# A change to a kernel

A Trainium2 kernel in raw Bass. Each change is traced through the code before it is run; then its result is given, and at the end why.

## The inputs

From the reference program:

~~~python
D_MODEL = 1024
BATCH = 1
SEQ = 256
DEPTH = 1
CONV_CH = 512
CONV_WIDTH = 31
N_HEADS = 8
N_KV_HEADS = 2
HEAD_DIM = 64
WINDOW = 128
ATTN_BLOCK = 128
N_GROUPS = 4
EXPERTS_PER_GROUP = 8
N_EXPERTS = N_GROUPS * EXPERTS_PER_GROUP
EXPERT_TOP_K = 2
D_FF_EXPERT = 512
MOE_BLOCK = 128
NORM_EPS = 1e-6
Q_DIM = N_HEADS * HEAD_DIM
KV_DIM = N_KV_HEADS * HEAD_DIM
IN_COLS = 2 * CONV_CH + Q_DIM + 2 * KV_DIM + 2 * D_MODEL
GRID_W = 64
CTX_LEN = 256
EPS = 1e-6
AXIS_ROPE_DIM = HEAD_DIM // 2
ROPE_THETA = 10000.0
Q_BLOCK = 128
HY_DIM = D_MODEL // 2
HY_ORDER = 2
HY_SHORT = 3
HY_EMB_BANDS = 16
HY_EMB_DIM = 1 + 2 * HY_EMB_BANDS
HY_FFN = 64
HY_FAST_DECAY = 0.3
HY_SLOW_DECAY = 1.5
HY_TARGET = 1e-2
Q_DIM_2 = N_HEADS * HEAD_DIM
KV_DIM_2 = N_KV_HEADS * HEAD_DIM
HY_COLS = (HY_ORDER + 1) * HY_DIM
GATE_COLS = 2 * D_MODEL
IN_COLS_2 = Q_DIM_2 + 2 * KV_DIM_2 + HY_COLS + GATE_COLS
PEER_HEADS = 8
PEER_N_KEYS = 128
PEER_N_EXPERTS = PEER_N_KEYS * PEER_N_KEYS
PEER_DK = 256
def setup_inputs(seed=0):
    out = dict(first_inputs(seed))
    for name, value in second_inputs(seed + 1).items():
        if name != "x":
            out[name + "_2"] = value
    return out
def setup_inputs(seed=0):
    import zlib
    import numpy as np
    out = dict(_drawn_inputs(seed))
    spreads = {}
    factors = {'g_mix': 2.696,
     'ln_conv_b': 3.033,
     'sinks': 3.08,
     'b_group': 4.952,
     'b_expert': 3.096,
     'norm_mix_g_2': 5.067,
     'norm_ffn_g_2': 23.96,
     'q_norm_g_2': 23.706,
     'k_norm_g_2': 27.862,
     'hy_conv_b_2': 4.854,
     'hf_b1_2': 5.451,
     'hf_b2_2': 5.047,
     'hf_b3_2': 3.728,
     'hf_freq_2': 8.0,
     'final_norm_g_2': 7.849,
     'b_dw': 3.029,
     'ln_conv_g': 4.182}
    for name, (base, spread) in spreads.items():
        noise = np.random.default_rng([zlib.crc32(name.encode()), seed]).standard_normal(out[name].shape)
        drawn = base * np.exp(spread * noise) if base else spread * noise
        out[name] = __import__('jax').numpy.asarray(drawn.astype(out[name].dtype))
    for name, factor in factors.items():
        out[name] = (out[name] * factor).astype(out[name].dtype)
    return out
~~~

## The kernel

This version passes the check below. Parts that the changes do not touch are left out, as marked.

~~~python
from contextlib import ExitStack
import numpy as np
import concourse.bass as bass
from concourse import mybir
P = 128
F32 = mybir.dt.float32
I32 = mybir.dt.int32
U32 = mybir.dt.uint32
ALU = mybir.AluOpType
ACT = mybir.ActivationFunctionType
AX = mybir.AxisListType
T = 256
NT = T // P
D = 1024
KD = D // P
CH = 512
KC = CH // P
TAPS = 31
HEADS, KV, HD = 8, 2, 64
# ... lines 20 to 25 left out
SLOTS = 6
PIECE = 4096
STEPS = EXPERTS // 2
MAXSTEPS = (EXPERTS + EXTRA) // 2
PH, PKEYS, PTOP = 8, 128, 16
PICKS = PH * PTOP
ROWBUFS = 24
# ... lines 33 to 36 left out
EPS = 1e-6
# ... lines 38 to 72 left out
def build(nc, A, out):
    ctx = ExitStack()
    with ctx:
        def sb(name, shape, dt=F32):
            return ctx.enter_context(nc.sbuf_tensor(name, shape, dt))
        def sem(name):
            return ctx.enter_context(nc.semaphore(name))
        psum = ctx.enter_context(nc.psum_tensor("psum", [P, 8, 512], F32))
        ring = sb("ring", [P, SLOTS, PIECE])
        resid = sb("resid", [P, NT, D])
        scratch = sb("scratch", [P, NT, D])
        tok2 = sb("tok2", [P, NT, D])
        actT = sb("actT", [P, KD, T])
        spec = sb("spec", [P, 2, 2, NT, CH])
        dft = sb("dft", [P, 2, NT, T])
        idft = sb("idft", [P, 2 * NT, T])
        arena1 = sb("arena1", [P, 4224])
# ... lines 90 to 95 left out
        ones = sb("ones", [P, P])
        before = sb("before", [P, P])
# ... lines 98 to 100 left out
        colsA = sb("colsA", [P, 104])
# ... lines 102 to 106 left out
        scT = sb("scT", [P, KD, 2])
# ... lines 108 to 112 left out
        epscol = sb("epscol", [P, 1])
# ... lines 114 to 127 left out
        mtmp = {"a": arena1[:, 0:1024].rearrange("p (b c) -> p b c", b=2), "b": arena2[:, 1024:2048].rearrange("p (b c) -> p b c", b=2)}
        normjunk = arena1[:, 0:2 * D].rearrange("p (a d) -> p a d", d=D)
        qjunk = qT[:, :, :].rearrange("p c t -> p (c t)").unsqueeze(1).to_broadcast([P, NT, D])
        mergedT = tok2[:, :, :].rearrange("p a (c t) -> p (a c) t", t=T)
        filt = spec[:, :, :, :, :].rearrange("p o m a c -> p a (o m) c")
        decay = tok2[:, :, :].rearrange("p a (m c) -> p a m c", m=2)
        fsmall = arena2[0:64, 0:2048].rearrange("p (a t) -> p a t", t=T)
        feat = arena2[0:33, 2048:2304]
        w1s = arena2[0:33, 2304:2368]
        w23 = arena2[0:64, 2368:2496].rearrange("p (a n) -> p a n", a=2)
# ... lines 138 to 144 stand in the diff
        prm = kflat[:, 0:384].rearrange("p (a t) -> p a t", t=P)
        prmD = kflat[0:4, 384:448]
# ... lines 147 to 149 left out
        yrow = tok2[0:BOTH, 0, :]
        xT = arena1[:, 0:KD * BOTH].rearrange("p (k c) -> p k c", k=KD)
        hidT = arena1[:, 1024:1024 + 4 * BOTH].rearrange("p (k c) -> p k c", k=4)
        silu = arena1[0:BOTH, 1536:2048]
        hrow = arena1[0:BOTH, 2048:2560]
# ... lines 155 to 178 left out
        gbias = scratch[0:1, :, :].rearrange("p a (b n) -> p (a b) n", n=512)
# ... lines 180 to 182 left out
        cand = spec[:, 1, :, :, :].rearrange("p a b c -> p (a b c)")
# ... lines 184 to 187 left out
        top_v = qflat[:, 0:512].rearrange("p (t c k) -> p t c k", t=NT, k=PTOP)
        top_i = qflat[:, 512:1024].bitcast(U32).rearrange("p (t c k) -> p t c k", t=NT, k=PTOP)
        top_f = kflat[:, 0:512].rearrange("p (t c k) -> p t c k", t=NT, k=PTOP)
        best = kflat[:, 512:768].rearrange("p (t h k) -> p t h k", t=NT, k=PTOP)
        where = kflat[:, 768:1024].bitcast(U32).rearrange("p (t n) -> p t n", t=NT)
        wi = vflat[:, 0:256].bitcast(U32).rearrange("p (t n) -> p t n", t=NT)
        wf = vflat[:, 256:512].rearrange("p (t n) -> p t n", t=NT)
        dots = aflat[:, 0:256].rearrange("p (t n) -> p t n", t=NT)
# ... lines 196 to 216 stand in the diff
        def on_vector(j, i):
            return j == LAST and i % 2 == 1
        def sums_to(j, i):
            return GROUP * j + (i // 2 if j == LAST else i) + 1
        def row_reader(n):
            table, j = TURNS[n // GROUP]
            i = n % GROUP
            if table == "u":
                return "dotted", GROUP * j + i + 1
            if on_vector(j, i):
                return "added", i // 2 + 1
            return "summed", sums_to(j, i)
        gate_rows = nc.dram_tensor("gate_rows", (1, 2 * D), F32, kind="Internal").ap()
        bank_full = [sem(f"bank_full{b}") for b in range(8)]
        bank_read = [sem(f"bank_read{b}") for b in range(8)]
        piece_in = [sem(f"piece_in{s}") for s in range(SLOTS)]
        piece2_in = [sem(f"piece2_in{s}") for s in range(SLOTS)]
# ... lines 234 to 242 stand in the diff
            if name not in events:
                events[name] = sem(name)
            return events[name]
        def kpiece(w, c0, n=512):
            return w[:, c0:c0 + n].rearrange("(k p) n -> p k n", p=P)
        w_in, w_in2, ada = A["w_in"][0], A["w_in_2"][0], A["ada_w_2"][0]
        ada_groups = ((0, 1, 2, 3), (6, 7, 8, 9), (4, 5, 10, 11))
        GATE_ROWS = 2
        g0 = 3 * CH + 2 * KV * HD
        ada_of = [[(f"ada{j}", kpiece(ada, 512 * j)) for j in js] for js in ada_groups]
        pieces = [("wa", kpiece(w_in, 0)), ("wg", kpiece(w_in, CH)), ("wq", kpiece(w_in, 2 * CH)),
                  ("wkv", kpiece(w_in, 3 * CH, 2 * KV * HD)), ("filt4", A["hf_w4_2"][0]),
                  ("g00", kpiece(w_in, g0)), ("g01", kpiece(w_in, g0 + 512)),
                  ("o0", A["w_conv_out"][0].rearrange("(k p) n -> p k n", p=P))]
        pieces += ada_of[0] + ada_of[1]
# ... lines 258 to 264 stand in the diff
        g2 = h0 + 3 * CH
        pieces2 = [("q", kpiece(w_in2, 0)), ("kv", kpiece(w_in2, CH, 2 * KV * HD)),
                   ("hy0", kpiece(w_in2, h0)), ("hy1", kpiece(w_in2, h0 + CH)), ("hy2", kpiece(w_in2, h0 + 2 * CH)),
                   ("room", None),
                   ("o0", A["w_attn_out_2"][0].rearrange("(k p) n -> p k n", p=P)),
                   ("g00", kpiece(w_in2, g2)), ("g01", kpiece(w_in2, g2 + 512)),
                   ("o1", A["w_hy_out_2"][0].rearrange("(k p) n -> p k n", p=P)),
                   ("g10", kpiece(w_in2, g2 + D)), ("g11", kpiece(w_in2, g2 + D + 512)),
                   ("wo0", kpiece(A["w_out_2"][0], 0)), ("wo1", kpiece(A["w_out_2"][0], 512)),
                   ("keys", None),
                   ("pq0", kpiece(A["peer_wq_2"][0], 0)), ("pq1", kpiece(A["peer_wq_2"][0], 512)),
                   ("pq2", kpiece(A["peer_wq_2"][0], 1024)), ("pq3", kpiece(A["peer_wq_2"][0], 1536))]
        room = [n for n, _ in pieces2].index("room") % SLOTS
        place2 = {n: (i % SLOTS, i // SLOTS + 1 - (i % SLOTS == room and i >= SLOTS)) for i, (n, _) in enumerate(pieces2)}
        def view(slot, src):
            k, n = src.shape[1], src.shape[2]
            return ring[:, slot, 0:k * n].rearrange("p (k n) -> p k n", k=k)
        def pview(places, name, n=512):
# ... lines 283 to 289 stand in the diff
                a = sum(w for _, w in stat_cols.values())
                assert a + n <= 384
                stat_cols[name] = (a, n)
            a, w = stat_cols[name]
            assert w == n
            return st[:, a:a + n]
        def rep_(ap, axis, shape):
            return ap.unsqueeze(axis).to_broadcast(shape)
        groups = {}
        def full(eng, name):
            b, n = groups[name]
            eng.wait_ge(bank_full[b], n)
            return psum[:, b, :]
        def emptied(eng, name):
            b, n = groups[name]
            eng.wait_ge(bank_read[b], n)
        block = ctx.enter_context(nc.Block())
        @block.tensor
        def _(pe):
            fills = [0] * 8
            turns = {}
            everyday = [tuple(range(8))]
            def bank(name, among=None):
                among = among or everyday[-1]
                turns[among] = turns.get(among, 0) + 1
                b = among[turns[among] % len(among)]
                if fills[b]:
                    pe.wait_ge(bank_read[b], fills[b])
                fills[b] += 1
                groups[name] = (b, fills[b])
                return b
            def mm(o, lhsT, rhs, k, n):
                return nc.tensor.matmul(o, lhsT, rhs, start=(k == 0), stop=(k == n - 1))
# ... lines 323 to 350 left out
            def landed(places, name):
                s, n = places[name]
                pe.wait_ge((piece_in if places is place1 else piece2_in)[s], 16 * n)
            pe.wait_ge(const_in, 16 * N_CONST)
            for t in range(NT):
                half_T("xn", scratch, "xn_ready", t)
            pe.wait_ge(prm_in, 16 * N_PRM)
# ... lines 358 to 418 left out
            def gate_unit(pl, tag, br, i):
                landed(pl, f"g{br}{i // 2}")
                wg = pview(pl, f"g{br}{i // 2}")
                b = bank(f"{tag}g{br}{i}")
                for c in range(2):
                    m = (2 * (i % 2) + c) * P
                    for k in range(KD):
                        last = mm(psum[:, b, c * T:(c + 1) * T], wg[:, k, m:m + P], actT[:, k, :], k, KD)
                last.then_inc(bank_full[b], 1)
            def out_unit(pl, tag, br, src, i):
                wo = ring[:, pl[f"o{br}"][0], :].rearrange("p (k n) -> p k n", k=KC)
                b = bank(f"{tag}o{br}{i}")
                for c in range(2):
                    m = (2 * i + c) * P
                    for k in range(KC):
                        last = mm(psum[:, b, c * T:(c + 1) * T], wo[:, k, m:m + P], src[:, k, :], k, KC)
                last.then_inc(bank_full[b], 1)
            def ada_rows(p):
# ... lines 437 to 461 stand in the diff
                b = bank(f"yt{t}")
# ... lines 463 to 469 stand in the diff
                b = bank(f"yb{g}")
                for c in range(2):
                    for t in range(NT):
# ... lines 473 to 480 stand in the diff
                emptied(pe, f"yb{g}")
            for i in range(4):
                out_unit(place1, "a", 0, yactT, i)
# ... lines 484 to 488 left out
            emptied(pe, "wq0")
            emptied(pe, "wq1")
# ... lines 491 to 505 left out
            ada_rows(1)
            gate_unit(place1, "a", 1, 0)
# ... lines 508 to 514 stand in the diff
                if h % 2 == 0:
                    bank(f"pv{h // 2}")
                b = groups[f"pv{h // 2}"][0]
                g = (h // 4) * HD
                s = pTbuf[:, h % 4, :]
                mm(psum[r, b, 0:P], vtok[:, 0, g:g + HD], s[:, 0:P], 0, 1)
                mm(psum[r, b, P:T], vtok[:, 0, g:g + HD], s[:, P:2 * P], 0, 2)
                last = mm(psum[r, b, P:T], vtok[:, 1, g:g + HD], s[:, 2 * P:3 * P], 1, 2)
                if h % 2:
# ... lines 524 to 529 stand in the diff
                    b = bank(f"pt{h}")
# ... lines 531 to 536 stand in the diff
            def merge(pl, tag, branches, only=(0, 1)):
                for br in only:
                    src, need = branches[br]
                    landed(pl, f"o{br}")
                    wo = ring[:, pl[f"o{br}"][0], :].rearrange("p (k n) -> p k n", k=KC)
                    for half in range(2):
                        landed(pl, f"g{br}{half}")
                        wg = pview(pl, f"g{br}{half}")
# ... lines 545 to 576 left out
            pe.wait_ge(ev("amerged"), 1)
# ... lines 578 to 594 left out
            mm(psum[:, b, 0:32], before[:, :], asg[:, 0, :], 0, 1)
            mm(psum[:, b, 32:64], ones[:, :], asg[:, 0, :], 0, 2)
# ... lines 597 to 606 stand in the diff
                    last = mm(psum[:, b, 0:256], actT[:, k, t * P:(t + 1) * P], w[:, k, :], k, KD)
                last.then_inc(bank_full[b], 1)
            for b in range(8):
                pe.wait_ge(bank_read[b], fills[b])
            def rows_T(c0, c1):
                for c in range(c0, c1):
                    for t in range(NT):
                        last = mm(psum[:, c // 4, (c % 4) * BOTH:(c % 4 + 1) * BOTH], xcols[:, t, c, :], pairx[:, t, :], t, NT)
# ... lines 615 to 621 left out
            def landed_both(slots, i):
                for h in range(2):
                    pe.wait_ge(piece_in[slots + h], 16 * i + 16 * (base_use[slots + h] + 1))
# ... lines 625 to 820 left out
            def sum_rows(j):
                t = j // 4
                if j % 4 == 0:
                    for n in range(2):
                        bank(f"acc{t}{n}", (4 + 2 * t + n,))
                for i in range(GROUP):
                    if on_vector(j, i):
                        continue
                    b, use = row_place("v", j, i)
                    pe.wait_ge(ev(f"row_in{b}"), 16 * use)
                    pe.wait_ge(ev("diag_ready"), sums_to(j, i))
# ... lines 832 to 838 stand in the diff
                sum_rows(j)
        @block.sync
        def _(sp):
# ... lines 842 to 847 stand in the diff
            for nm, n in rows_A:
                sp.dma_start(prm[r:r + n, 0, :], A[nm][0].rearrange("(r c) -> r c", c=P)).then_inc(prm_in, 16)
                r += n
            sp.dma_start(prm[r:r + 36, 0, :], A["hy_conv_w_2"][0].rearrange("j (r c) -> (j r) c", c=P)).then_inc(prm_in, 16)
            r += 36
            sp.dma_start(prm[r:r + 12, 0, :], A["hy_conv_b_2"][0].rearrange("(r c) -> r c", c=P)).then_inc(prm_in, 16)
            r += 12
            sp.dma_start(prm[r:r + 8, 0, :], A["hy_skip_2"][0].rearrange("j (r c) -> (j r) c", c=P)).then_inc(prm_in, 16)
            assert r + 8 == 100
            sp.dma_start(prm[0:124, 1, :], A["w_dw"][0, :, 0, :].rearrange("j (r c) -> (j r) c", c=P)).then_inc(prm_in, 16)
            sp.dma_start(prm[0:48, 2, :], A["ada_b_2"][0].rearrange("(r c) -> r c", c=P)).then_inc(prm_in, 16)
            for i, nm in enumerate(("hf_b1_2", "hf_b2_2", "hf_b3_2", "hf_freq_2")):
# ... lines 860 to 863 left out
            sp.dma_start(w1s, A["hf_w1_2"][0]).then_inc(ev("filt_in"), 16)
# ... lines 865 to 877 stand in the diff
                dst = ring[0:64, s, 0:2048] if nm == "filt4" else view(s, src)
                sp.dma_start(dst, src).then_inc(piece_in[s], 16)
                if nm == "filt4":
                    for dstt, cn in ((before, "c_before"), (rel, "c_rel"), (iota, "c_iota")):
                        sp.dma_start(dstt[:, :], A[cn]).then_inc(ev("tables_in"), 16)
                    sp.dma_start(tok2[:, :, :], A["c_decay"].rearrange("p a m c -> p a (m c)")).then_inc(dec_in, 16)
                if nm == "wkv":
                    filled("xn11")
                    for a, c0 in ((0, 2 * D), (1, 5 * D)):
                        sp.dma_start(scratch[0:1, a, :], A["ada_b_2"][:, c0:c0 + D]).then_inc(ev("gbias_in"), 16)
                if nm == "wq":
                    sp.dma_start(dft[:, :, :, :], A["c_dft"]).then_inc(ev("tables_in"), 16)
                    sp.dma_start(idft[:, :, :], A["c_idft"]).then_inc(ev("tables_in"), 16)
                    sp.dma_start(rope[:, :, :, :], A["c_rope"]).then_inc(ev("tables_in"), 16)
                if nm == "wo0":
                    filled("pt7")
                    sp.dma_start(ctxr, A["ctx_2"][0].rearrange("(t p) d -> p t d", p=P)).then_inc(ctx_in, 16)
            def expert_piece(s, e):
                h, j = s % 2, s // 2
                w = (A["w_gate"], A["w_up"], A["w_down"])[j][0]
                src = w[e, :, :] if isinstance(e, int) else w[bass.ds(e, 1), :, :].rearrange("e k n -> (e k) n")
# ... lines 899 to 908 stand in the diff
            def expert_step(i, experts):
# ... lines 910 to 922 left out
            for i, (nm, src) in enumerate(pieces2):
# ... lines 924 to 930 left out
                if nm == "keys":
                    kp = ring[:, s, 0:2048].rearrange("p (a h d) -> p a h d", a=2, d=P)
                    for half, knm in enumerate(("peer_keys1_2", "peer_keys2_2")):
                        sp.dma_start(kp[:, half, :, :], A[knm][0].rearrange("h n d -> n h d")).then_inc(
                            (ev("keys1_in"), piece2_in[s])[half], 16)
                    continue
                sp.dma_start(view(s, src), src).then_inc(piece2_in[s], 16)
                if nm == "q":
                    sp.wait_ge(ev("amerged"), 1)
                    sp.dma_start(gfrow, A["g_final"].rearrange("(a n) -> a n", a=1).to_broadcast([P, D])).then_inc(ev("gf_in"), 16)
                if nm == "g11":
                    filled("pw3")
# ... lines 943 to 949 stand in the diff
                sp.wait_ge(ev("final_ready"), t + 1)
                sp.dma_start(out[0, t * P:(t + 1) * P, :], resid[:, t, :]).then_inc(ev("out_sent"), 16)
# ... lines 952 to 966 stand in the diff
                tab = A["peer_u_2" if table == "u" else "peer_v_2"][0]
# ... lines 968 to 980 stand in the diff
        def _(act):
            counts = {}
            def a(ins, name=None):
                s = ev(name) if name else act_step
                counts[s.name] = counts.get(s.name, 0) + 1
                ins.then_inc(s, 1)
                act.wait_ge(s, counts[s.name])
            def last(ins, name):
                b, n = groups[name]
                ins.then_inc(bank_read[b], 1)
                act.wait_ge(bank_read[b], n)
            def squares(tag, src, ready=None, junk=scratch):
                for t in range(NT):
                    if ready:
                        act.wait_ge(ev(ready), t + 1)
                    if tag == "xn":
                        act.wait_ge(ev(f"x_in{t}"), 16)
                    a(nc.scalar.activation(junk[:, t, :], src[:, t, :], ACT.Square, accum_out=stat(f"{tag}_ss")[:, t:t + 1]))
                    a(nc.scalar.activation(stat(f"{tag}_sd")[:, t:t + 1], stat(f"{tag}_ss")[:, t:t + 1], ACT.Sqrt, bias=epscol[:, 0:1], scale=1.0 / D), f"{tag}_sd")
            def take_T(name, scale, bias=None):
                for g in range(4):
                    ps = full(act, f"{name}{g}")
                    for c in range(2):
                        k = 2 * g + c
                        kw = {} if bias is None else {"bias": bias[:, k:k + 1]}
                        ins = nc.scalar.activation(actT[:, k, :], ps[:, c * T:(c + 1) * T], ACT.Identity, scale=scale[:, k:k + 1], **kw)
                    last(ins, f"{name}{g}")
            def half_out(name, t, scale, bias=None):
                ps = full(act, f"{name}{t}0")
                for c in range(4):
                    kw = {} if bias is None else {"bias": bias[:, c:c + 1]}
                    ins = nc.scalar.activation(actT[:, c, t * P:(t + 1) * P], ps[:, c * P:(c + 1) * P], ACT.Identity, scale=scale[:, c:c + 1], **kw)
# ... lines 1013 to 1021 stand in the diff
                act.wait_ge(ev("sine_arg"), i + 1)
                a(nc.scalar.activation(fsmall[:, 2 * i, :], fsmall[:, 2 * i + 1, :], ACT.Sin), "sine_done")
# ... lines 1024 to 1036 left out
            ps = full(act, "k1")
            for g in range(KV):
                for half in range(2):
                    ins = nc.scalar.activation(kdup[half * HD:(half + 1) * HD, g, 0:T], ps[g * HD:(g + 1) * HD, 0:T], ACT.Copy)
            last(ins, "k1")
            copy_out("v1", vtok[:, 0:2, :].rearrange("p t c -> p (t c)"), 256)
            def gate_out(br, i):
# ... lines 1044 to 1068 stand in the diff
                ps = full(act, f"s0{par}").rearrange("p (i k) -> p i k", i=4)
                dst = prob1[:, 0, :, 0:P].rearrange("p (i r) k -> p r i k", r=2)[:, par, :, :]
                last(nc.scalar.activation(dst, ps, ACT.Copy, scale=HD ** -0.5), f"s0{par}")
            for par in range(2):
                for pr in range(2):
                    ps = full(act, f"s1{par}{pr}").rearrange("p (i k) -> p i k", i=2)
                    dst = prob1[:, 1, 4 * pr:4 * pr + 4, :].rearrange("p (i r) k -> p r i k", r=2)[:, par, :, :]
                    last(nc.scalar.activation(dst, ps, ACT.Copy, scale=HD ** -0.5), f"s1{par}{pr}")
            ada_out(1)
            def gate_of(tag, j):
                br, i = j // 4, j % 4
                if j >= 2:
                    emptied(act, f"{tag}o{(j - 2) // 4}{(j - 2) % 4}")
                copy_out(f"{tag}g{br}{i}", sgate[tag][:, j % 2, :], func=ACT.Sigmoid)
            for t in range(NT):
                act.wait_ge(ev("p1_shift"), t + 1)
                w = P * (t + 1)
                a(nc.scalar.activation(prob1[:, t, :, 0:w], prob1[:, t, :, 0:w], ACT.Exp))
                a(nc.scalar.activation(stat("p1_es", 16)[:, 8 * t:8 * t + 8], stat("p1_sm", 16)[:, 8 * t:8 * t + 8], ACT.Exp), "p1_exp")
# ... lines 1088 to 1103 stand in the diff
                act.wait_ge(ev(ready), t + 1)
                a(nc.scalar.activation(junk[:, t, :], src[:, t, :], ACT.Square, accum_out=stat(f"{tag}_ss")[:, t:t + 1]))
                a(nc.scalar.activation(stat(f"{tag}_sd")[:, t:t + 1], stat(f"{tag}_ss")[:, t:t + 1], ACT.Sqrt, bias=epscol[:, 0:1], scale=1.0 / D), f"{tag}_sd")
            square("rn", resid, "ah_ready", 0)
            half_out("rn", 0, xgain)
            square("rn", resid, "ah_ready", 1)
            half_out("rn", 1, xgain)
            take_T("cx", modsc[:, 1, :], mod[:, 0:KD, 1])
            for t in range(NT):
                ps = full(act, f"ckv{t}")
                nc.scalar.activation(kvt[:, t * T:t * T + P], ps[:, 0:P], ACT.Copy)
                last(nc.scalar.activation(vtok[:, 2 + t, :], ps[:, P:2 * P], ACT.Copy), f"ckv{t}")
# ... lines 1116 to 1119 left out
            act.wait_ge(ev("rt_top"), 1)
            for t in range(NT):
                a(nc.scalar.activation(stat("rt_e1")[:, t:t + 1], rt[:, 144 + 8 * t + 1:144 + 8 * t + 2], ACT.Exp, bias=stat("rt_nv")[:, t:t + 1]), "rt_e1")
            act.wait_ge(ev("ck_ss"), 1)
            a(nc.scalar.activation(stat("ck_sd", 4), stat("ck_ss", 4), ACT.Sqrt, bias=epscol[:, 0:1], scale=1.0 / HD), "ck_sd")
            act.wait_ge(ev("trips_ready"), 1)
            n_iter = act.value_load(trips[0:1, 0:1], min_val=STEPS, max_val=MAXSTEPS)
            with act.Fori(0, n_iter) as i:
                act.wait_ge(ev("gate_full"), i + 1)
                nc.scalar.activation(silu, psum[0:BOTH, 3, :], ACT.Silu).then_inc(ev("silu_ready"), 1)
                act.wait_ge(ev("hidT_full"), i + 1)
                nc.scalar.activation(hidT.rearrange("p k c -> p (k c)"), psum[:, 2, 0:4 * BOTH], ACT.Copy).then_inc(ev("hidT_ready"), 1)
                act.wait_ge(ev("pairT_full"), i + 1)
                nc.scalar.activation(pairT, psum[:, 7, 0:T], ACT.Copy).then_inc(ev("pairT_ready"), 1)
                act.wait_ge(ev("down_full0"), i + 1)
                nc.scalar.activation(yrow[:, 0:512], psum[0:BOTH, 5, :], ACT.Copy).then_inc(ev("y_ready0"), 1)
            a(nc.scalar.activation(stat("warm", 1), epscol[:, 0:1], ACT.Sqrt))
# ... lines 1137 to 1220 left out
            def diagonals(j):
                act.wait_ge(ev("weights_ready"), j + 1)
                for i in range(GROUP):
# ... lines 1224 to 1228 left out
                    nc.scalar.activation(diag[:, i, :], ident[:, :], ACT.Identity, scale=gates[:, j // 4, k:k + 1]).then_inc(ev("diag_ready"), 1)
# ... lines 1230 to 1245 left out
        def _(dve):
            counts = {}
            V = nc.vector
            def v(ins, name=None):
                s = ev(name) if name else dve_step
                counts[s.name] = counts.get(s.name, 0) + 1
                ins.then_inc(s, 1)
                dve.wait_ge(s, counts[s.name])
            def v_pair(ins):
                counts[dve_step.name] = counts.get(dve_step.name, 0) + 1
                ins.then_inc(dve_step, 1)
# ... lines 1257 to 1259 left out
            def last(ins, name):
                b, n = groups[name]
                ins.then_inc(bank_read[b], 1)
# ... lines 1263 to 1272 left out
            def half_out(name, t, scale, bias=None):
                ps = full(dve, f"{name}{t}1")
                for c in range(4):
                    k = 4 + c
                    o, i = actT[:, k, t * P:(t + 1) * P], ps[:, c * P:(c + 1) * P]
                    if bias is None:
                        ins = V.tensor_scalar(o, i, scale[:, k:k + 1], None, ALU.mult)
                    else:
                        ins = V.tensor_scalar(o, i, scale[:, k:k + 1], bias[:, k:k + 1], ALU.mult, ALU.add)
# ... lines 1282 to 1291 stand in the diff
            C1 = 6.28125
            C2 = 2 * np.pi - C1
            MAGIC = 12582912.0
            for i in range(3):
                x, n = fsmall[:, 2 * i + 1, :], fsmall[:, 6, :]
                ps = full(dve, f"f{i}")
# ... lines 1298 to 1303 left out
            def keys_dup(name, c0, done=None):
                ps = full(dve, name)
                for g in range(KV):
                    for half in range(2):
                        ins = V.tensor_copy(kdup[half * HD:(half + 1) * HD, g, c0:c0 + T], ps[g * HD:(g + 1) * HD, 0:T])
# ... lines 1309 to 1312 left out
            def conv_half(hf):
# ... lines 1314 to 1319 left out
                for j in range(TAPS):
                    for c in range(2 * hf, 2 * hf + 2):
# ... lines 1322 to 1324 left out
                        if j == 0:
                            V.tensor_scalar(yT[:, c, :], vpad[:, c, 0:T], w, colsA[:, 8 + c:9 + c], ALU.mult, ALU.add).then_inc(ev("tap"), 1)
# ... lines 1327 to 1493 left out
            sums = rt[:, 640:896].rearrange("p (r n) -> p r n", r=2)
# ... lines 1495 to 1671 left out
            def hy_gate(o, g):
                src = (zs[:, 0:4, :], y1T)[o]
                gate = (zs[:, 4:8, :], zs[:, 8:12, :])[o]
                ps = full(dve, f"I{o}{g}")
                for c in range(2):
                    k = 2 * g + c
                    ins = V.scalar_tensor_tensor(prod[:, k * T:(k + 1) * T], src[:, k, :], colsA[:, 92 + 4 * o + k:93 + 4 * o + k],
# ... lines 1679 to 1728 left out
            def best_of(t, g):
                emptied(dve, f"ks{t}{g}")
# ... lines 1731 to 1737 stand in the diff
                top16(sums)
                v_done()
            def rows_of_table(t, g):
                n = 2 * PTOP
# ... lines 1742 to 1744 left out
                for half, op, arg in halves:
                    v_pair(V.tensor_scalar(wi[:, half, ns], where[:, t, ns], arg, None, op))
# ... lines 1747 to 1765 left out
            def picks_of(j):
# ... lines 1767 to 1769 left out
                b3 = best[:, t, 2 * g:2 * g + 2, :]
                v(V.tensor_tensor(gates_of(j), b3, b3[:, :, 0:1].to_broadcast([P, 2, PTOP]), ALU.subtract), "best_shift")
            def dots_of(j):
                t = j // 4
                x = psum[:, 2 * t:2 * t + 2, :].rearrange("p b c -> p (b c)")
                if j % 4 == 0:
                    for n in range(2):
                        full(dve, f"xp{t}{n}")
                for i in range(GROUP):
# ... lines 1779 to 1785 stand in the diff
                dve.wait_ge(ev("dotted"), GROUP * (j + 1))
                v(V.tensor_copy(stat("dummy", 1), epscol[:, 0:1]), "dots_ready")
            def weigh(j):
# ... lines 1789 to 1792 left out
                v(V.tensor_tensor(g3, g3, rep_(stat("gsum"), 2, [P, 2, PTOP]), ALU.mult))
# ... lines 1794 to 1796 left out
            def add_rows(j):
                acc = scratch[:, 0, :]
                for i in range(GROUP):
                    if not on_vector(j, i):
                        continue
                    b, use = row_place("v", j, i)
                    k = GROUP * (j % 4) + i
# ... lines 1804 to 1812 stand in the diff
                dve.wait_ge(ev("summed"), sums_to(4 * t + 3, GROUP - 1))
                acc = psum[:, 4 + 2 * t:6 + 2 * t, :].rearrange("p b c -> p (b c)")
                o = scratch[:, 0, :]
                if t == 1:
                    v(V.tensor_tensor(o, o, acc, ALU.add))
                    v(V.tensor_tensor(o, o, g2row, ALU.mult))
                else:
                    v(V.tensor_tensor(o, g2row, acc, ALU.mult))
                v(V.tensor_tensor(resid[:, t, :], resid[:, t, :], o, ALU.add), "x3_ready")
# ... lines 1822 to 1863 left out
~~~

## The check

Each version is built for the chip and then run in the instruction-level simulator with its race detector on. The run must end, and the outputs must be finite and agree with the reference within bounds. A version can fail by a data race, a semaphore race, a deadlock, NaN or inf, wrong values, a read of memory that it has not written, or a refusal by the build. The simulator fills memory that was never written with NaN and refuses most reads of bytes that still belong to an earlier tile.

## Change 1, to the kernel above

~~~diff
--- before.py
+++ after.py
@@ -138,7 +138,7 @@
         absb = arena2[:, 2560:3584].rearrange("p (a c) -> p a c", a=2)
         ctxr = arena2[:, 2048:4096].rearrange("p (a d) -> p a d", d=D)
         mrow = attnT[:, :, :].rearrange("p c t -> p (c t)").rearrange("p (b n) -> p b n", n=512)
-        ctxw = arena1[:, 2176:4224].rearrange("p (k n) -> p k n", k=KD)
+        grow = arena1[:, 1024:1536]
         sg1 = arena1[:, 2176:4224].rearrange("p (i c) -> p i c", c=512)
         kvt = qT[:, :, :].rearrange("p c t -> p (c t)")
         kflat = kdup[:, :, :].rearrange("p a t -> p (a t)")
@@ -196,21 +196,13 @@
         gates = aflat[:, 256:512].rearrange("p (t n) -> p t n", t=NT)
         rowid = aflat[:, 512:768].bitcast(I32).rearrange("p (t n) -> p t n", t=NT)
         rowf = aflat[:, 768:1024].rearrange("p (t n) -> p t n", t=NT)
-        ROW_SLOTS = (1, 2, 3, 4)
-        SPARE_ROWS = 5
-        spare_rows = [tok2[:, 0, :], tok2[:, 1, :], spec[:, 1, :, :, :].rearrange("p a b c -> p (a b c)")[:, 1024:2048],
-                      dft[:, :, :, :].rearrange("p a t c -> p (a t c)"), idft[:, :, :].rearrange("p a t -> p (a t)")]
+        ROW_SLOTS = (1, 2, 3, 4, 5, 0)
         g2row = dft[:, :, :, :].rearrange("p a t c -> p (a t c)")
         flrow = idft[:, :, :].rearrange("p a t -> p (a t)")
         dotjunk = scratch
         diag = arena2[:, :].rearrange("p (i c) -> p i c", c=P)
-        def row_buf(b, use):
-            if b < 16:
-                return ring[:, ROW_SLOTS[b // 4], (b % 4) * D:(b % 4 + 1) * D]
-            if b < 16 + SPARE_ROWS and use == 1:
-                return spare_rows[b - 16]
-            slot, r = (5, 3) if b == 16 else (0, b - 17) if b < 21 else (5, b - 21)
-            return ring[:, slot, r * D:(r + 1) * D]
+        def row_buf(b):
+            return ring[:, ROW_SLOTS[b // 4], (b % 4) * D:(b % 4 + 1) * D]
         def row_place(table, j, i):
             n = TURNS.index((table, j)) * GROUP + i
             return n % ROWBUFS, n // ROWBUFS + 1
@@ -234,9 +226,11 @@
         prm_in = sem("prm_in")
         const_in = sem("const_in")
         ctx_in = sem("ctx_in")
+        grow_in = sem("grow_in")
         dec_in = sem("dec_in")
         act_step = sem("act_step")
         dve_step = sem("dve_step")
+        pool_step = sem("pool_step")
         pe_step = sem("pe_step")
         events = {}
         def ev(name):
@@ -258,7 +252,8 @@
         pieces += [("g10", kpiece(w_in, g0 + D)), ("g11", kpiece(w_in, g0 + D + 512)),
                    ("o1", A["w_attn_out"][0].rearrange("(k p) n -> p k n", p=P))]
         pieces += ada_of[2]
-        pieces += [("wo0", kpiece(A["w_out"][0], 0)), ("wo1", kpiece(A["w_out"][0], 512))]
+        pieces += [("wo0", kpiece(A["w_out"][0], 0)), ("wo1", kpiece(A["w_out"][0], 512)),
+                   ("ctxkv", kpiece(w_in2, CH, 2 * KV * HD))]
         place1 = {n: (i % SLOTS, i // SLOTS + 1) for i, (n, _) in enumerate(pieces)}
         base_use = [len([1 for i in range(len(pieces)) if i % SLOTS == s]) for s in range(SLOTS)]
         h0 = CH + 2 * KV * HD
@@ -283,7 +278,7 @@
             s = places[name][0]
             k = PIECE // n if n != 256 else KD
             return ring[:, s, 0:k * n].rearrange("p (k n) -> p k n", k=k)
-        N_CONST, N_PRM = 3, 19
+        N_CONST, N_PRM = 4, 19
         stat_cols = {}
         def stat(name, n=NT):
             if name not in stat_cols:
@@ -437,25 +432,34 @@
                 js = ada_groups[p]
                 for j in js:
                     landed(place1, f"ada{j}")
-                gate = p == GATE_ROWS
-                m = 1 if gate else 2
-                n = KD + gate
                 b = bank(f"mr{p}")
-                if gate:
-                    pe.wait_ge(ev("gbias_in"), 16 * 2)
-                    for g in range(4):
-                        mm(psum[32 * g:32 * g + 1, b, :], ones[0:1, 0:1], gbias[:, g, :], 0, n)
                 for k in range(KD):
                     for g, j in enumerate(js):
-                        last = mm(psum[32 * g:32 * g + m, b, :], scT[:, k, 0:m], pview(place1, f"ada{j}")[:, k, :], k + gate, n)
+                        last = mm(psum[32 * g:32 * g + 2, b, :], scT[:, k, :], pview(place1, f"ada{j}")[:, k, :], k, KD)
                 last.then_inc(bank_full[b], 1)
+            def ada_gate_bias():
+                pe.wait_ge(ev("gbias_in"), 16 * 2)
+                b = bank(f"mr{GATE_ROWS}")
+                for g in range(4):
+                    last = mm(psum[32 * g:32 * g + 1, b, :], ones[0:1, 0:1], gbias[:, g, :], 0, KD + 1)
+                return last
+            def ada_gate_step(k):
+                b = groups[f"mr{GATE_ROWS}"][0]
+                js = ada_groups[GATE_ROWS]
+                if k == 0:
+                    for j in js:
+                        landed(place1, f"ada{j}")
+                for g, j in enumerate(js):
+                    last = mm(psum[32 * g:32 * g + 1, b, :], scT[:, k, 0:1], pview(place1, f"ada{j}")[:, k, :], k + 1, KD + 1)
+                if k == KD - 1:
+                    last.then_inc(bank_full[b], 1)
             def ada_columns(p):
                 emptied(pe, f"mr{p}")
                 b = bank(f"mt{p}")
                 for m in range(4):
                     last = nc.tensor.transpose(psum[:, b, m * P:(m + 1) * P], mrow[:, p, m * P:(m + 1) * P], ident[:, :])
                 last.then_inc(bank_full[b], 1)
-            for i in range(3):
+            for i in range(4):
                 gate_unit(place1, "a", 0, i)
             pe.wait_ge(ev("conv_ready"), 1)
             for t in range(NT):
@@ -463,7 +467,8 @@
                 for c in range(KC):
                     last = nc.tensor.transpose(psum[:, b, c * P:(c + 1) * P], yT[:, c, t * P:(t + 1) * P], ident[:, :])
                 last.then_inc(bank_full[b], 1)
-            gate_unit(place1, "a", 0, 3)
+            emptied(pe, "prm")
+            ada_rows(0)
             for t in range(NT):
                 emptied(pe, f"yt{t}")
             for g in range(2):
@@ -473,8 +478,6 @@
                         last = nc.tensor.transpose(psum[:, b, c * T + t * P:c * T + t * P + P],
                                                    ytok[:, t, (2 * g + c) * P:(2 * g + c + 1) * P], ident[:, :])
                 last.then_inc(bank_full[b], 1)
-            emptied(pe, "prm")
-            ada_rows(0)
             filter_abs(0)
             landed(place1, "o0")
             for g in range(2):
@@ -508,7 +511,6 @@
             ada_columns(1)
             for i in range(1, 4):
                 gate_unit(place1, "a", 1, i)
-            ada_rows(2)
             def pv1(h):
                 r = slice((h % 2) * HD, (h % 2) * HD + HD)
                 emptied(pe, f"pt{h}")
@@ -524,6 +526,7 @@
                     last.then_inc(bank_full[b], 1)
                 return last
             def attend1():
+                ada_gate_bias()
                 pe.wait_ge(ev("p1_ready"), 2)
                 emptied(pe, "v1")
                 for h in range(HEADS):
@@ -531,6 +534,7 @@
                     for i, (t, kc) in enumerate(((0, 0), (1, 0), (1, 1))):
                         last = nc.tensor.transpose(psum[:, b, i * P:(i + 1) * P], prob1[:, t, h, kc * P:(kc + 1) * P], ident[:, :])
                     last.then_inc(bank_full[b], 1)
+                    ada_gate_step(h)
                     if h:
                         pv1(h - 1)
                 pv1(HEADS - 1)
@@ -597,10 +601,10 @@
             mm(psum[:, b, 32:64], before[:, :], asg[:, 1, :], 1, 2)
             mm(psum[:, b, 64:96], ones[:, :], asg[:, 0, :], 0, 2)
             mm(psum[:, b, 64:96], ones[:, :], asg[:, 1, :], 1, 2).then_inc(bank_full[b], 1)
-            pe.wait_ge(ev("ctxw_in"), 16)
+            landed(place1, "ctxkv")
             for g in range(4):
                 emptied(pe, f"cx{g}")
-            w = ctxw
+            w = pview(place1, "ctxkv", 256)
             for t in range(NT):
                 b = bank(f"ckv{t}")
                 for k in range(KD):
@@ -832,7 +836,7 @@
                     first = j % 4 == 0 and i == 0
                     final = j % 4 == 3 and i == (GROUP - 2 if j == LAST else GROUP - 1)
                     for n in range(2):
-                        last = nc.tensor.matmul(psum[:, 4 + 2 * t + n, :], diag[:, i, :], row_buf(b, use)[:, n * 512:(n + 1) * 512],
+                        last = nc.tensor.matmul(psum[:, 4 + 2 * t + n, :], diag[:, i, :], row_buf(b)[:, n * 512:(n + 1) * 512],
                                                 start=first, stop=final)
                     last.then_inc(ev("summed"), 1)
             for j in range(LAST + 1):
@@ -842,6 +846,7 @@
             for t in range(NT):
                 sp.dma_start(resid[:, t, :], A["x"][0, t * P:(t + 1) * P, :]).then_inc(ev(f"x_in{t}"), 16)
             sp.dma_start(ident[:, :], A["c_ident"]).then_inc(const_in, 16)
+            sp.dma_start(view(0, pieces[0][1]), pieces[0][1]).then_inc(piece_in[0], 16)
             rows_A = [("g_mix", 8), ("b_dw", 4), ("ln_conv_g", 4), ("ln_conv_b", 4), ("norm_mix_g_2", 8),
                       ("norm_ffn_g_2", 8), ("g_ffn", 8)]
             r = 0
@@ -865,13 +870,15 @@
             sp.dma_start(feat, A["c_feat"]).then_inc(ev("filt_in"), 16)
             sp.dma_start(w23[:, 0, :], A["hf_w2_2"][0]).then_inc(ev("filt_in"), 16)
             sp.dma_start(w23[:, 1, :], A["hf_w3_2"][0]).then_inc(ev("filt_in"), 16)
-            last_reader = {**{f"ada{j}": f"mr{p}" for p, js in enumerate(ada_groups) for j in js}, "filt4": "h13", "wa": "wa1", "wg": "wg1",
+            last_reader = {**{f"ada{j}": f"mr{p}" for p, js in enumerate(ada_groups) for j in js}, "ctxkv": "ckv1", "filt4": "h13", "wa": "wa1", "wg": "wg1",
                            "wq": "wq1", "wkv": "v1", "o0": "ao03", "g00": "ag01", "g01": "ag03", "o1": "ao13",
                            "g10": "ag11", "g11": "ag13", "wo0": "ax10", "wo1": "ax11"}
             def filled(name):
                 b, n = groups[name]
                 sp.wait_ge(bank_full[b], n)
             for i, (nm, src) in enumerate(pieces):
+                if i == 0:
+                    continue
                 s = i % SLOTS
                 if i >= SLOTS:
                     filled(last_reader[pieces[i - SLOTS][0]])
@@ -899,10 +906,7 @@
                 k = 4 if j == 2 else KD
                 sp.dma_start(ring[:, s, :].rearrange("p (k n) -> p k n", k=k),
                              src.rearrange("(p k) n -> p k n", p=P)).then_inc(piece_in[s], 16)
-            for s in (1, 2, 3, 4, 5, 0):
-                if s == 5:
-                    sp.wait_ge(ev("amerged"), 1)
-                    sp.dma_start(ctxw, kpiece(w_in2, CH, 2 * KV * HD)).then_inc(ev("ctxw_in"), 16)
+            for s in (2, 3, 4, 5, 0, 1):
                 prev = [nm for i, (nm, _) in enumerate(pieces) if i % SLOTS == s][-1]
                 filled(last_reader[prev])
                 expert_piece(s, s % 2)
@@ -943,7 +947,7 @@
                     sp.wait_ge(ev("grow_sent"), 16 * 4)
                     sp.dma_start(g1row, gate_rows[0:1, 0:D].to_broadcast([P, D])).then_inc(ev("g1_in"), 16)
                 if nm == "pq3":
-                    sp.wait_ge(ev("dotted"), 16 + SPARE_ROWS)
+                    filled("I11")
                     sp.dma_start(g2row, gate_rows[0:1, D:2 * D].to_broadcast([P, D])).then_inc(ev("g2_in"), 16)
                     sp.dma_start(flrow, A["final_norm_g_2"].rearrange("(a n) -> a n", a=1).to_broadcast([P, D])).then_inc(ev("g2_in"), 16)
             for t in range(NT):
@@ -952,15 +956,15 @@
             sp.wait_ge(ev("out_sent"), 16 * NT)
         @block.gpsimd
         def _(pool):
-            nc.gpsimd.memset(ones[:, :], 1.0).then_inc(const_in, 16)
-            nc.gpsimd.memset(epscol[:, :], EPS).then_inc(const_in, 16)
-            nc.gpsimd.memset(mrow, 0.0).then_inc(ev("rows_zero"), 1)
+            nc.gpsimd.memset(epscol[:, :], EPS).then_inc(ev("pool_set"), 1)
+            nc.gpsimd.memset(ones[:, :], 1.0).then_inc(const_in, 32)
+            nc.gpsimd.memset(mrow, 0.0).then_inc(ev("pool_set"), 1)
             for dst, nm in ((rbias[:, 0:GROUPS], "b_group"), (rbias[:, GROUPS:], "b_expert"), (sinkrow[:, :], "sinks"),
                             (qkg[:, 0, :], "q_norm_g_2"), (qkg[:, 1, :], "k_norm_g_2")):
                 pool.dma_start(dst, A[nm].to_broadcast([P, A[nm].shape[1]])).then_inc(ev("bcast_in"), 16)
             pool.dma_start(wroute[:, :, 0:GROUPS], A["w_group"][0].rearrange("(p k) n -> p k n", p=P)).then_inc(ev("bcast_in"), 16)
             pool.dma_start(wroute[:, :, GROUPS:], A["w_expert"][0].rearrange("(p k) n -> p k n", p=P)).then_inc(ev("bcast_in"), 16)
-            slot_reader = {0: "bx11", 4: "keyT3", 8: "pq01", 12: "pq11", 21: "pq21", ROWBUFS + 17: "pq31"}
+            slot_reader = {1: "bx11", 2: "keyT3", 3: "pq01", 4: "pq11", 5: "pq21", 0: "pq31"}
             for turn, (table, j) in enumerate(TURNS):
                 if table == "u":
                     pool.wait_ge(ev("rowid_ready"), j + 1)
@@ -968,13 +972,13 @@
                 for i in range(GROUP):
                     n = turn * GROUP + i
                     b, use = row_place(table, j, i)
-                    if n in slot_reader:
-                        full(pool, slot_reader[n])
+                    if n < ROWBUFS and n % 4 == 0:
+                        full(pool, slot_reader[ROW_SLOTS[n // 4]])
                     if n >= ROWBUFS:
                         reader, count = row_reader(n - ROWBUFS)
                         pool.wait_ge(ev(reader), count)
                     k = GROUP * (j % 4) + i
-                    pool.indirect_dma_start(out=row_buf(b, use), out_offset=None, in_=tab,
+                    pool.indirect_dma_start(out=row_buf(b), out_offset=None, in_=tab,
                                             in_offset=bass.IndirectOffsetOnAxis(ap=rowid[:, j // 4, k:k + 1], axis=0)).then_inc(
                                                 ev(f"row_in{b}"), 16)
         @block.scalar
@@ -1013,9 +1017,11 @@
                 last(ins, f"{name}{t}0")
             def copy_out(name, dst, w=512, func=ACT.Copy, **kw):
                 last(nc.scalar.activation(dst, full(act, name)[:, 0:w], func, **kw), name)
+            act.dma_start(colsA[:, 0:8], A["g_mix"][0].rearrange("(k p) -> p k", p=P), allow_slow_non_contiguous=True).then_inc(const_in, 16)
+            act.wait_ge(ev("pool_set"), 1)
+            a(nc.scalar.activation(stat("warm", 1), epscol[:, 0:1], ACT.Sqrt))
+            squares("xn", resid)
             act.wait_ge(const_in, 16 * N_CONST)
-            squares("xn", resid)
-            act.wait_ge(ev("cols_ready"), 1)
             for t in range(NT):
                 half_out("xn", t, colsA[:, 0:8])
             def sine(i):
@@ -1044,25 +1050,26 @@
                 dst = mergedT[:, 2 * i:2 * i + 2, :].rearrange("p c t -> p (c t)") if br == 0 else sg1[:, i, :]
                 copy_out(f"ag{br}{i}", dst, func=ACT.Sigmoid)
             def ada_out(p):
-                m = 1 if p == GATE_ROWS else 2
                 ps = full(act, f"mr{p}")
                 for g in range(4):
-                    ins = nc.scalar.activation(mrow[32 * g:32 * g + m, p % 2, :], ps[32 * g:32 * g + m, :], ACT.Copy)
+                    if p == GATE_ROWS:
+                        ins = nc.scalar.activation(grow[32 * g:32 * g + 1, :], ps[32 * g:32 * g + 1, :], ACT.Copy)
+                    else:
+                        ins = nc.scalar.activation(mrow[32 * g:32 * g + 2, p, :], ps[32 * g:32 * g + 2, :], ACT.Copy)
                 last(ins, f"mr{p}")
             emptied(act, "h13")
-            for i in range(3):
+            for i in range(4):
                 gate_out(0, i)
             for t in range(NT):
                 act.wait_ge(ev("ln_var"), t + 1)
                 a(nc.scalar.activation(stat("ln_sd")[:, t:t + 1], stat("ln_v")[:, t:t + 1], ACT.Sqrt, bias=epscol[:, 0:1]), "ln_sd")
-            gate_out(0, 3)
             for g in range(2):
                 ps = full(act, f"yb{g}")
                 for c in range(2):
                     k = 2 * g + c
                     ins = nc.scalar.activation(yactT[:, k, :], ps[:, c * T:(c + 1) * T], ACT.Silu, scale=colsA[:, 12 + k:13 + k], bias=colsA[:, 16 + k:17 + k])
                 last(ins, f"yb{g}")
-            act.wait_ge(ev("rows_zero"), 1)
+            act.wait_ge(ev("pool_set"), 2)
             ada_out(0)
             act.wait_ge(ev("filters_ready"), 1)
             for par in range(2):
@@ -1088,16 +1095,14 @@
                 gate_out(1, t)
             gate_out(1, 2)
             gate_out(1, 3)
-            ada_out(2)
-            for g in range(4):
-                act.dma_start(gate_rows[0:1, 512 * g:512 * (g + 1)], mrow[32 * g:32 * g + 1, GATE_ROWS % 2, :]).then_inc(ev("grow_sent"), 16)
             for h in range(HEADS):
                 copy_out(f"pt{h}", pTbuf[:, h % 4, 0:384], 384)
-                if h == 2:
-                    act.wait_ge(ev("grow_sent"), 16 * 4)
                 if h % 2 == 0 and h:
                     copy_out(f"pv{h // 2 - 1}", attnT[:, h // 2 - 1, :], T)
             copy_out("pv3", attnT[:, 3, :], T)
+            ada_out(GATE_ROWS)
+            for g in range(4):
+                act.dma_start(gate_rows[0:1, 512 * g:512 * (g + 1)], grow[32 * g:32 * g + 1, :]).then_inc(ev("grow_sent"), 16)
             act.wait_ge(ctx_in, 16)
             squares("cx", ctxr, None, qjunk)
             def square(tag, src, ready, t, junk=scratch):
@@ -1282,10 +1287,10 @@
                 last(ins, f"{name}{t}1")
             dve.wait_ge(const_in, 16 * N_CONST)
             norm_rows("xn", resid, "xn_ready")
+            for t in range(NT):
+                half_out("xn", t, colsA[:, 0:8])
             ps = full(dve, "prm")
-            v(V.tensor_copy(colsA[:, 0:100], ps[:, 0:100]), "cols_ready")
-            for t in range(NT):
-                half_out("xn", t, colsA[:, 0:8])
+            v(V.tensor_copy(colsA[:, 8:100], ps[:, 8:100]))
             v(V.tensor_copy(colsB[:, :], ps[:, 104:228]))
             v(V.tensor_copy(colsC[:, :], ps[:, 228:276]))
             v(V.tensor_copy(colsD[:, :], ps[0:64, 276:280]))
@@ -1731,7 +1736,7 @@
                 for h in (2 * g, 2 * g + 1):
                     top16([(top_v[:, t, c, :], top_i[:, t, c, :], S[:, t, c, :]) for c in (2 * h, 2 * h + 1)])
                 v_done()
-                sums = [(best[:, t, h, :], where[:, t, h * PTOP:(h + 1) * PTOP], cand[:, (h % 2) * 256:(h % 2 + 1) * 256]) for h in (2 * g, 2 * g + 1)]
+                sums = [(best[:, t, h, :], where[:, t, h * PTOP:(h + 1) * PTOP], cand[:, h * 256:(h + 1) * 256]) for h in (2 * g, 2 * g + 1)]
                 for h, (_, _, c) in zip((2 * g, 2 * g + 1), sums):
                     v_pair(V.tensor_tensor(c.rearrange("p (a b) -> p a b", a=PTOP), rep_(top_v[:, t, 2 * h, :], 2, [P, PTOP, PTOP]),
                                            rep_(top_v[:, t, 2 * h + 1, :], 1, [P, PTOP, PTOP]), ALU.add))
@@ -1779,7 +1784,7 @@
                     b, use = row_place("u", j, i)
                     k = GROUP * (j % 4) + i
                     dve.wait_ge(ev(f"row_in{b}"), 16 * use)
-                    V.tensor_tensor_reduce(dotjunk[:, i % 2, :], row_buf(b, use), x, 1.0, 0.0, ALU.mult, ALU.add,
+                    V.tensor_tensor_reduce(dotjunk[:, i % 2, :], row_buf(b), x, 1.0, 0.0, ALU.mult, ALU.add,
                                            dots[:, t, k:k + 1]).then_inc(ev("dotted"), 1)
                     if i:
                         dve.wait_ge(ev("dotted"), GROUP * j + i)
@@ -1804,9 +1809,9 @@
                     w = gates[:, j // 4, k:k + 1]
                     dve.wait_ge(ev(f"row_in{b}"), 16 * use)
                     if i == 1:
-                        V.tensor_scalar(acc, row_buf(b, use), w, None, ALU.mult).then_inc(ev("added"), 1)
+                        V.tensor_scalar(acc, row_buf(b), w, None, ALU.mult).then_inc(ev("added"), 1)
                     else:
-                        V.scalar_tensor_tensor(acc, row_buf(b, use), w, acc, ALU.mult, ALU.add).then_inc(ev("added"), 1)
+                        V.scalar_tensor_tensor(acc, row_buf(b), w, acc, ALU.mult, ALU.add).then_inc(ev("added"), 1)
                     dve.wait_ge(ev("added"), i // 2 + 1)
             def into_residual(t):
                 dve.wait_ge(ev("g2_in"), 32)
~~~

### Trace

1. The diff, hunk by hunk.
   - `ctxw` goes; `grow` becomes `arena1[:, 1024:1536]`.
   - Row buffers become six ring slots; the spares are dropped.
   - Semaphores `grow_in` and `pool_step` appear; no printed line uses them.
   - `pieces` gains `ctxkv`.
   - `N_CONST` goes 3 to 4.
   - `ada_rows` loses its gate case, which becomes `ada_gate_bias` and `ada_gate_step`.
   - Gate unit 3 and `ada_rows(0)` move on PE.
   - `attend1` opens `mr2` and adds one step per head.
   - The context keys and values read the ring.
   - SP sends piece 0 early; the expert order starts at slot 2; `pq3` waits on `I11`.
   - Pool memsets are reordered with new increments; `slot_reader` is rekeyed.
   - Act loads `g_mix` by DMA, starts its squares early and copies the gate row after the heads.
   - DVE takes `xn` before `prm`; `cand` uses `h * 256`.

2. `const_in`. The increments are 16 from the `ident` DMA, 32 from the `ones` memset and 16 from the `g_mix` DMA: 64 in all. The waits are `16 * N_CONST` = 64. Only the full set reaches 64, so a partial meeting is impossible. The count closes.

3. `epscol`. Pool writes it first with `pool_set` +1, and Act waits for 1 before `warm` and the squares. Can the `mrow` memset meet that wait first? It is the third memset on Pool, and each Q7 core runs its instructions in order. The `epscol` memset thus finishes first on every core. Act waits for 2 before `ada_out(0)`, which closes `mrow`.

4. `colsA`. The DMA puts `g_mix[k*128+p]` into column k, the layout that `scale[:, k:k + 1]` uses. DVE now writes only `colsA[:, 8:100]`, disjoint from the DMA's columns. Act dropped its `cols_ready` wait; its printed later reads are `colsA[:, 12 + k:13 + k]` and `colsA[:, 16 + k:17 + k]` on `yb`. That bank comes from `ytok`, downstream of the convolution, whose first tap on DVE reads `colsA[:, 8 + c:9 + c]`, after the copy and its step wait. Data dependence orders it. Waits on `cols_ready` in left-out lines cannot be judged.

5. Ring places. The pieces are `wa` 0, `wg` 1, `wq` 2, `wkv` 3, `filt4` 4, `g00` 5, `g01` 6, `o0` 7, `ada0..3` 8 to 11, `ada6..9` 12 to 15, `g10` 16, `g11` 17, `o1` 18, `ada4,5,10,11` 19 to 22, `wo0` 23, `wo1` 24, `ctxkv` 25. Piece 25 sits in slot 1 as use 5, and SP waits `filled("mr2")` first, through `last_reader["ada4"]`. `base_use[1]` becomes 5, computed from the same list. The expert load of slot 1 comes last, after `ckv1`, the reader of `ctxkv`. The early piece 0 writes `view(0, ...)` once; `if i == 0: continue` prevents a second load. These close.

6. `ada_rows(0)` earlier on PE. `mr0` is opened after `yt1`; then come `yb0` and `yb1`. Act reads `yb0` and `yb1` before `mr0`, and PE issues both `yb` groups after `mr0` is complete, with `last.then_inc` already given. No cycle forms, because `mr0` waits on nothing PE issues later except the Act copies of `yb`.

7. `attend1` and `mr2`. `ada_gate_bias()` executes `b = bank(f"mr{GATE_ROWS}")`. `bank` picks `among[turns[among] % len(among)]`, and if `fills[b]` is nonzero emits `pe.wait_ge(bank_read[b], fills[b])`. Does the rotation come back to that bank while the group is still open? The whole body of `attend1` and `pv1` is printed, and every `bank` call in it uses the default set. Let `mr2` take turn T, with `fills[b]` becoming F.
   - h = 0: `pt0` is T+1; step 0; no `pv1`.
   - h = 1: `pt1` is T+2; step 1; `pv1(0)` opens `pv0` at T+3.
   - h = 2: `pt2` is T+4; step 2; `pv1(1)` opens nothing, since 1 is odd.
   - h = 3: `pt3` is T+5; step 3; `pv1(2)` opens `pv1` at T+6.
   - h = 4: `pt4` is T+7; step 4; `pv1(3)` opens nothing.
   - h = 5: `pt5` is T+8.

   `everyday` starts as `tuple(range(8))`, so turn T+8 is the bank of turn T. A left-out line could install a smaller default set, but there are only eight PSUM banks, so the rotation would only return sooner.

8. What that wait needs. At `pt5` PE executes `pe.wait_ge(bank_read[b], F)`. The F-th read of that bank is the `last(ins, f"mr{p}")` in Act's `ada_out(GATE_ROWS)`. Its `full(act, "mr2")` waits `bank_full[b]` at F, which only `if k == KD - 1: last.then_inc(bank_full[b], 1)` provides. KD is 1024 / 128 = 8, so that is `ada_gate_step(7)`, in the pass h = 7. PE's stream is in order, and the wait stands in the pass h = 5, before steps 5, 6 and 7. PE waits for a read of a group that PE itself has not finished.

9. Could another increment release it? `bank_read[b]` is raised once per group read, and earlier groups of that bank account for F - 1. Act moreover places `ada_out(GATE_ROWS)` after all eight `pt` copies and `pv3`, and stops at `full(act, "pt5")`. So Act waits on PE and PE waits on Act. Was the earlier order free of this? There `ada_rows(2)` finished `mr2` before any head, and Act ran `ada_out(2)` before the `pt` copies, so the bank was released in time. The change removed exactly that.

10. `grow` and `gbias`. `grow` holds columns 1024 to 1535 of `arena1`; `sg1` starts at 2176 and `mtmp["a"]` ends at 1024, so those do not meet. The other `arena1` views of that time are left out. `gbias` is read on PE from `scratch[0:1]` after `gbias_in` reaches 32. `ones[0:1, 0:1]` is closed by `const_in`. The four row groups of `mr2` lie in different quadrants of one bank, and the PSUM page of the Trainium skill states that `first_mm` clears only the quadrants written, so the four `start` flags do not disturb each other.

11. Later parts. `cand[:, h * 256:(h + 1) * 256]` ends at 2048, which is 2 * 2 * 512, the size of `spec[:, 1]`. Row buffers 0 to 23 map to `ROW_SLOTS[b // 4]`, index at most 5, and each first use waits for that slot's reader at n = 0, 4, ..., 20. `g2row` and `flrow` overlay `dft` and `idft`; SP waits `filled("I11")`, the name of an inverse transform group, and the spare rows that once used them are gone. Nothing fails here on printed lines.

12. Weighing. The cycle of steps 7 to 9 lies wholly in printed code and holds on every schedule: PE stops at the bank request for `pt5`, Act at its copy, and SP at `filled("pt7")` after `wo0`. The earlier changes show no printed fault, and the unseen `arena1` views could give at most a possible one. The forecast is a hang in the first block's attention, before any output is sent.

Verdict before the run: it deadlocks (chance of passing: 4 in 100).

### Result

The version deadlocked.

~~~text
DeadlockException: Deadlock detected!
simulate(): machine quiescent with 30 timeline(s) still parked — deadlock:
  Core 0: PE waits for ACT, ACT waits for PE.
  The program has branches, so an instruction said to be still to come may never run.
  Core 0: PE is stuck at 
~~~

## Trying a fix

Steps 7 to 9 found this fault. The message's "PE waits for ACT, ACT waits for PE" is that cycle; its 30 parked timelines are unnamed, and it breaks off at "PE is stuck at". The repair must keep the bank of `mr2` out of rotation through `attend1`.

~~~diff
--- before.py
+++ after.py
@@ -528,4 +528,8 @@
             def attend1():
                 ada_gate_bias()
+                usual = everyday[-1]
+                held = usual.index(groups[f"mr{GATE_ROWS}"][0])
+                rest = [usual[(held + i) % len(usual)] for i in range(1, len(usual))]
+                everyday.append(tuple(rest[-1:] + rest[:-1]))
                 pe.wait_ge(ev("p1_ready"), 2)
                 emptied(pe, "v1")
@@ -539,4 +543,5 @@
                         pv1(h - 1)
                 pv1(HEADS - 1)
+                everyday.pop()
             def merge(pl, tag, branches, only=(0, 1)):
                 for br in only:
@@ -1104,4 +1109,5 @@
             for g in range(4):
                 act.dma_start(gate_rows[0:1, 512 * g:512 * (g + 1)], grow[32 * g:32 * g + 1, :]).then_inc(ev("grow_sent"), 16)
+            act.wait_ge(ev("grow_sent"), 16 * 4)
             act.wait_ge(ctx_in, 16)
             squares("cx", ctxr, None, qjunk)
~~~

The twelve banks opened for heads now skip the open one, so step 7 can complete `mr2`; Act still reads it after `pv3`. With the full set of eight, seven remain, starting at the next. Act's new wait for 64 keeps `hidT`, which overlays `grow`, from being written while the four DMAs read it. Remaining risks are left-out long-lived groups, left-out waits on `cols_ready`, and left-out users of `arena1`; a pass is more likely than not. Chance of passing: 75 in 100.

The patched version passed the check.

The run confirms that holding the open bank out of the draws ends the deadlock; it does not show whether the patch's `grow_sent` wait was needed, and the patched version was not run on a chip. The patch cures the fault. Keeping the bank out of rotation was not the only repair, as the forecast's "must" says: finishing `mr2` and letting Act read it before the heads, as the kernel before the change did, also avoids the cycle. The forecast's "twelve banks opened for heads" are twelve draws over at most seven banks. It gives up one bank during the heads; Act also waits for the gate row's DMAs before its context squares. For `hidT` alone the same wait before the expert loop would be early enough, but the uses of `normjunk` stand in left-out lines, so the printed code does not show how late the wait may come.

## Why change 1 failed

The rule comes from the code: a group left open across a rotation must not have its bank requested before its own last matmul, nor ahead of any other PE work that its reader waits for. In the kernel before the change, `ada_rows(2)` finished the group before `attend1`, and Act ran `ada_out(2)` before the `pt` copies. These are real semaphore waits in in-order streams, so a chip would hang too (not run).

The trace in hindsight. Steps 7 to 9 decided it, and their count holds. Step 6's words "except the Act copies of `yb`" fit only Act's read of `mr0`; the matmuls of `mr0` wait for none of those copies, and its finding that no cycle forms there stands.

Step 10 is false in "The other `arena1` views of that time are left out": `normjunk`, `arena1[:, 0:2 * D]`, and the later `hidT`, starting at column 1024, are printed and overlap `grow` (1024 to 1535). Step 12's "unseen `arena1` views" repeats this. Act writes `hidT` with no printed wait of its own on `grow_sent`, so a possible race was passed over. The patched version adds that wait before the context squares; the failing version never got that far, so no run tested the need for it.

Step 4 left `cols_ready` waits in unprinted lines open, and the deadlock settles nothing after the heads. The patched version shares those lines and ran to its end, so no such wait is left hanging there.

To carry over. When an accumulation group is spread over a loop that draws banks from a rotation, count the draws from its opening to its last matmul and on to the last PE work that its reader waits for, and check that its bank does not come up among them.
